# A change to a kernel

A Trainium2 kernel in Tile. Each change is traced through the code before it is run; then its result is given, and at the end why.

## The inputs

From the reference program:

~~~python
D_MODEL = 1024
BATCH = 1
SEQ = 4096
DEPTH = 1
MIX_WIDTH = D_MODEL
A_WIDTH = MIX_WIDTH // 2
A_HEADS = 4
A_HEAD_DIM = A_WIDTH // A_HEADS
CHUNK = 128
CONV_K = 5
B_WIDTH = MIX_WIDTH - A_WIDTH
B_HEAD_DIM = 64
B_Q_HEADS = B_WIDTH // B_HEAD_DIM
B_KV_HEADS = 2
Q_PER_KV = B_Q_HEADS // B_KV_HEADS
WINDOW = 128
BLOCK = 128
N_BUCKETS = 32
MAX_DISTANCE = 128
EPS = 1e-6
NEG_INF = -1e30
IN_COLS = (2 * A_WIDTH + A_WIDTH + A_WIDTH + A_WIDTH + 4 * A_HEADS
           + B_WIDTH + 2 * B_KV_HEADS * B_HEAD_DIM + B_WIDTH)
kernel_name = 'hybrid_mlstm_swa_parallel_heads'
_drawn_inputs = setup_inputs
def setup_inputs(seed: int = 0) -> dict:
    key = jax.random.key(seed)
    ks = jax.random.split(key, 12)
    f32 = jnp.float32
    x = jax.random.normal(ks[0], (BATCH, SEQ, D_MODEL), f32)
    norm_w = 1.0 + 0.02 * jax.random.normal(ks[1], (DEPTH, D_MODEL), f32)
    w_in = jax.random.normal(ks[2], (DEPTH, D_MODEL, IN_COLS), f32) * (D_MODEL ** -0.5)
    conv_w = jax.random.normal(ks[3], (DEPTH, CONV_K, 2 * A_WIDTH), f32) * (CONV_K ** -0.5)
    conv_b = 0.02 * jax.random.normal(ks[4], (DEPTH, 2 * A_WIDTH), f32)
    ig_b = 0.1 * jax.random.normal(ks[5], (DEPTH, 2 * A_HEADS), f32)
    fg_b = (jnp.tile(jnp.linspace(3.0, 6.0, A_HEADS, dtype=f32), 2)[None, :]
            + 0.1 * jax.random.normal(ks[6], (DEPTH, 2 * A_HEADS), f32))
    gate_b = jnp.concatenate([ig_b, fg_b], axis=-1)
    mhn_w = 1.0 + 0.02 * jax.random.normal(ks[7], (DEPTH, A_WIDTH), f32)
    sink = 0.5 * jax.random.normal(ks[8], (DEPTH, B_Q_HEADS), f32)
    rel_bias = 0.5 * jax.random.normal(ks[9], (N_BUCKETS, B_Q_HEADS), f32)
    w_out = jax.random.normal(ks[10], (DEPTH, MIX_WIDTH, D_MODEL), f32) * (MIX_WIDTH ** -0.5)
    final_norm_w = 1.0 + 0.02 * jax.random.normal(ks[11], (D_MODEL,), f32)
    return {'x': x, 'norm_w': norm_w, 'w_in': w_in, 'conv_w': conv_w, 'conv_b': conv_b,
            'gate_b': gate_b, 'mhn_w': mhn_w, 'sink': sink, 'rel_bias': rel_bias,
            'w_out': w_out, 'final_norm_w': final_norm_w}
def setup_inputs(seed=0):
    import zlib
    import numpy as np
    out = dict(_drawn_inputs(seed))
    spreads = {}
    factors = {'norm_w': 3.337,
     'conv_b': 46.183,
     'mhn_w': 23.536,
     'sink': 64.0,
     'rel_bias': 3.081,
     'final_norm_w': 8.004}
    for name, (base, spread) in spreads.items():
        noise = np.random.default_rng([zlib.crc32(name.encode()), seed]).standard_normal(out[name].shape)
        drawn = base * np.exp(spread * noise) if base else spread * noise
        out[name] = jnp.asarray(drawn.astype(out[name].dtype))
    for name, factor in factors.items():
        out[name] = (out[name] * factor).astype(out[name].dtype)
    return out
~~~

## The kernel

This version passes the check below. Parts that the changes do not touch are left out, as marked.

~~~python
import math
from contextlib import ExitStack
import numpy as np
import concourse.bass as bass
import concourse.tile as tile
from concourse import mybir
from concourse.masks import make_identity
F32 = mybir.dt.float32
F32R = mybir.dt.float32r
BF16 = mybir.dt.bfloat16
AF = mybir.ActivationFunctionType
ALU = mybir.AluOpType
PSUM = bass.MemoryType.PSUM
DRAM = bass.MemoryType.DRAM
S = 4096
D = 1024
KT = 8
NH = 4
NCH = 32
EPS = 1e-6
BIG = 1e30
EV = 400
BUCKET_STARTS = [0, 1, 2, 3, 4, 5, 6, 7, 8, 12, 16, 23, 32, 46, 64, 91]
def f32(ap):
    return ap.bitcast(F32)
class Ctx:
    pass
def setup(nc, tc, A, es):
    c = Ctx()
    c.nc, c.tc, c.A, c.es = nc, tc, A, es
    c.cp = es.enter_context(tc.tile_pool(name="const", bufs=1))
    c.wp = es.enter_context(tc.tile_pool(name="wgt", bufs=12))
# ... lines 33 to 39 stand in the diff
    def psum(nb):
        if c.psum_es is not None:
            c.psum_es.close()
        c.psum_es = ExitStack()
        c.nb = nb
        pp.append(c.psum_es.enter_context(tc.tile_pool(name=f"psum{len(pp)}", bufs=1, space=PSUM, reuse_waits="tile")))
    c.psum = psum
    psum(nb)
    c.xT_d = dp.tile([KT // 2, 128, 4, S], F32, name="xT_d")
    c.at_d = dp.tile([NCH, 128, 512], F32, name="at_d")
    c.bv_d = dp.tile([8, 32, 512], F32, name="bv_d")
    c.m_d = dp.tile([2, NCH, NH, 128], F32, name="m_d")
    c.w_d = dp.tile([2, NCH, NH, 128], F32, name="w_d")
    c.q_d = dp.tile([NCH, 128, 512], F32, name="q_d")
    c.k_d = dp.tile([NCH, 128, 512], F32, name="k_d")
    c.kf_d = dp.tile([NCH, 128, 516], F32, name="kf_d")
    c.v_d = dp.tile([NCH, 128, 516], F32, name="v_d")
    c.cb_d = dp.tile([NCH, 128, 516], F32, name="cb_d")
    c.rs_d = dp.tile([16, 256], F32, name="rs_d")
    c.r_d = dp.tile([NCH, 2, 4, 128], F32, name="r_d")
    c.bt_d = dp.tile([4, 128, 2, 512], F32, name="bt_d")
    c.y_d = dp.tile([NCH, 128, KT, 128], F32, name="y_d")
    c.xo_d = dp.tile([NCH // 2, 2, 128, 4, 256], F32, name="xo_d")
    c.x0_d = dp.tile([2, 2, 128, 4, 256], F32, name="x0_d")
    c.wt_d = dp.tile([7, 2, 128, 2, 2, 512], F32, name="wt_d")
    c.ident = c.cp.tile([128, 128], F32, name="ident")
    make_identity(nc, c.ident)
    c.nw = c.cp.tile([128, KT], F32, name="nw")
    c.nhalf = c.cp.tile([128, 4], F32, name="nhalf")
    nc.gpsimd.memset(c.nhalf, -0.5)
    c.gbias = c.wp.tile([128, 512 + 4 * 320], F32, tag="w8", name="G")
    G = c.gbias[:, 0:512].rearrange("p (a b h n) -> p a b h n", a=2, b=2, h=NH)
    c.GI, c.GF = G[:, 0], G[:, 1]
    c.R = c.cp.tile([128, NCH, 2, 4], F32, name="R")
    c.dup = c.cp.tile([128, 4, 2, 128], F32R, tag="td", name="dup")
    return c
def xtile(c, shape, dt, name):
    return c.xp.tile(shape, dt, tag="x4", name=name)
def wtile(c, shape, name):
    return c.wp.tile(shape, F32R, tag="w8", name=name)
def stage(c, src, nk, ncol, name):
    st = xtile(c, [128, nk, ncol], F32, name)
    c.nc.sync.dma_start(st, src)
    return st
def load_split(c, dst_h, dst_l, src, k0, nk, ncol, name, scales=None, st=None):
    nc = c.nc
    st = stage(c, src, nk, ncol, name) if st is None else st
    for k in range(nk):
        s = (c.nw if scales is None else scales)[:, k0 + k:k0 + k + 1]
        nc.scalar.activation(dst_h[:, k, :], st[:, k, :], AF.Copy, scale=s)
        nc.vector.scalar_tensor_tensor(dst_l[:, k, :], st[:, k, :], s, f32(dst_h[:, k, :]),
                                       ALU.mult, ALU.subtract)
def win_src(c, k0, nk, c0, ncol):
    return c.A["w_in"][k0 * 128:(k0 + nk) * 128, c0:c0 + ncol].rearrange("(k p) n -> p k n", p=128)
def behind(c, ins):
    return c.tc.issue_after(ins.ins) if ins is not None else ExitStack()
def cost(w, f):
    f.cost = w
    return f
def interleave(fill, pieces):
    cum = np.cumsum([0.0] + [getattr(f, "cost", 1.0) for f in fill])
    done = 0
    for i, p in enumerate(pieces):
        while done < len(fill) and cum[done + 1] <= cum[-1] * i / len(pieces) + 1e-6:
            fill[done]()
            done += 1
        p()
    for f in fill[done:]:
        f()
def place(fill, pieces):
    cum = np.cumsum([0.0] + [getattr(f, "cost", 1.0) for f in fill])
    done = 0
    for at, p in sorted(pieces, key=lambda z: z[0]):
        while done < len(fill) and cum[done + 1] <= cum[-1] * at + 1e-6:
            fill[done]()
            done += 1
        p()
    for f in fill[done:]:
        f()
def three_k(nc, out, ops, first, last):
# ... lines 120 to 126 left out
def pass1(c):
    nc, tc, A = c.nc, c.tc, c.A
    NB = 16
    with ExitStack() as es:
# ... lines 131 to 196 left out
        def norm_rows(b, after=None):
# ... lines 198 to 210 left out
        def spread(b):
# ... lines 212 to 214 left out
            if b == 3:
                ps = c.ps("b", [128, 256], "rsp")
                for i in range(2):
                    nc.tensor.matmul(ps[:, i * 128:i * 128 + 128], RS3[0][:, i:i + 1].broadcast_to([128, 128]), c.ident,
                                     start=True, stop=True)
                LAST["rsb"] = nc.scalar.copy(RSB[b], ps)
# ... lines 221 to 285 left out
        def bias_tables():
            bps = c.ps("c", [128, 512], "bps")
# ... lines 288 to 304 left out
        KK, Q, V, XT, ST = {}, {}, {}, {}, {}
        def att_a(sl, g):
# ... lines 307 to 314 left out
            lo, hi = max(jl, 64 * half), min(jr, 320 + 64 * half)
            if g == 0:
                ST[sl] = []
            ps = ST[sl]
            ng, rs = c.NG[:, kv, n, :], c.R[:, n, kv, :]
            sp = c.ps("a", [128, 384], f"sp{sl}_{g}")
            qt = qb[kv * 2 + m][:, qc // 64 + half].rearrange("p z q -> p (z q)")
            for z in range(2):
                nc.tensor.matmul(sp[:, lo:hi], qt, kk[:, kv, z, col - 128 + lo:col - 128 + hi],
                                 start=(z == 0), stop=(z == 1))
            s = SB[(2 * sl + m) % 6][:, 256 * half + lo:256 * half + hi]
            nc.vector.tensor_tensor_reduce(out=s, in0=sp[:, lo:hi],
                                           in1=bias[0][:, kv * 2 + m, lo - 64 * half:hi - 64 * half],
                                           op0=ALU.add, op1=ALU.min, scale=-1.0,
                                           scalar=nsink[:, kv, half, m:m + 1], accum_out=ng[:, g:g + 1])
            ps.append(s)
            if g < 3:
                return
            for g in range(4):
                LAST["act"] = nc.scalar.activation(ps[g], ps[g], AF.Exp, scale=-1.0, bias=ng[:, g:g + 1],
                                                   accum_out=rs[:, g:g + 1])
        def sinks():
            for kv in range(2):
# ... lines 338 to 341 left out
                nc.vector.tensor_add(c.R[:, :, kv, :], c.R[:, :, kv, :], ng)
# ... lines 343 to 350 left out
        def att_t(sl, i):
            n = sl // 2
            ends = ((n > 0) * (0,) + (n < NCH - 1) * (1,))
            tp = c.ps("b", [128, 512], f"tp{sl}_{i}")
# ... lines 355 to 372 left out
        def att_o(sl, i):
            n, kv = sl // 2, sl % 2
            ends = ((n > 0) * (0,) + (n < NCH - 1) * (1,))
            if i == 0:
                OP[sl] = c.ps("c", [128, 512], f"op{sl}")
# ... lines 378 to 417 left out
        def transposes(b):
            xs = [x_in[2 * b], x_in[2 * b + 1]]
            XT[b] = []
            def unit(kk):
                tp = c.ps("pj", [128, 2, 256], f"xtp{b}_{kk}")
# ... lines 423 to 435 left out
        def kproj(b):
            R = {}
            def unit(k, j):
                if k == 0 and j == 0:
                    R["x"] = views(b)
                    R["p"] = c.ps("pj", [128, 256], f"kp{b}")
                (xh, xl), kp = R["x"], R["p"]
# ... lines 443 to 462 left out
        def vproj(b):
            R = {}
            def unit(i, k):
                n = 2 * b + i
                if k == 0:
                    R["x"] = views(b)
                    R[i] = c.ps("pj", [128, 2, 144], f"vp{n}")
                (xh, xl), vp = R["x"], R[i]
# ... lines 471 to 494 left out
        def qproj(b):
            R = {}
            Q[b] = []
            def unit(m, k, j):
                if k == 0 and j == 0:
                    R["x"] = views(b)
                    R[m] = c.ps("pj", [128, 256], f"qp{b}_{m}")
                (xh, xl), qp = R["x"], R[m]
# ... lines 503 to 538 left out
        def v2_units(ns):
            c.v2, T, R = {}, {}, {}
            def unit(n, k, j):
                if k == 0 and j == 0:
                    R[n] = c.ps("pj", [128, 512], f"v2p{n}")
# ... lines 544 to 548 left out
                nc.tensor.matmul(R[n], a, c.w2[0][k // 2][:, k % 2, m, :], start=(k == 0 and j == 0),
# ... lines 550 to 553 left out
                nc.scalar.copy(t[:, :, 0:128], R[n].rearrange("p (h d) -> p h d", h=NH))
# ... lines 555 to 683 left out
def gate2(c, wk):
    nc, tri = c.nc, c.tri
    gp = c.ps("b", [128, 4, 128], "gp")
# ... lines 687 to 701 left out
def gate3(c, wk):
    nc = c.nc
    cl, cm, a, b = c.g
    rp = c.ps("b", [1, 4, 128], "rp")
# ... lines 706 to 724 left out
def rnorm(c):
    nc = c.nc
    with behind(c, c.abv):
        nc.vector.reciprocal(c.R, c.R)
    tp = c.ps("b", [128, 2, 128], "rtp")
    for i in range(2):
        nc.tensor.transpose(tp[:, i, :], c.R[:, 16 * i:16 * i + 16].rearrange("p n a g -> p (n a g)"), c.ident)
# ... lines 732 to 735 left out
def gate4(c):
    nc = c.nc
    cl, cm, a, b, ml, dec, one = c.g
    mp = c.ps("b", [128, 4], "mp")
# ... lines 740 to 742 left out
    dp = c.ps("b", [128, 256], "dp")
# ... lines 744 to 763 left out
def gate5(c):
    nc = c.nc
    a, gt = c.g
    for i in (1, 0, 3):
        tp = c.ps("b", [128, 2, 128], f"tm{i}")
# ... lines 769 to 777 left out
def load_xt(c, b, off, name, k):
    nc = c.nc
    t0 = b * 512
    lo = max(t0 - off, 0)
    z = lo - (t0 - off)
# ... lines 783 to 785 left out
    nc.sync.dma_start(f32(t[:, :, z:]), c.xT_d[k // 2, :, 2 * (k % 2):2 * (k % 2) + 2, lo:t0 + 512])
# ... lines 787 to 791 left out
def pass2(c):
    nc, tc, A = c.nc, c.tc, c.A
    with ExitStack() as es:
# ... lines 795 to 809 left out
        nc.gpsimd.memset(C0, 0.0)
        CB, HL, XB = {NCH - 1: C0}, {}, {}
        c.late = {}
        VS, KTS, WV, KF, US = dict(c.v2), {}, {}, {}, {}
        def xv(b, k, lo, hi):
            if b < 7:
                return XB[b][k][:, 0, lo:hi], XB[b][k][:, 1, lo:hi]
            i, lo, hi = (14, lo, hi) if hi <= 258 else (15, lo - 256, hi - 256)
            t = c.x7[i][k // 2][:, k % 2]
            return t[:, 0, lo:hi], t[:, 1, lo:hi]
        def sunit(i):
            T = {}
            def load():
                T["u"] = xtile(c, [128, 4, 256], F32, f"u{i}")
                nc.gpsimd.dma_start(T["u"], c.xo_d[0, i])
            def sums():
                T["h"] = xtile(c, [128, 4, 256], F32R, f"uh{i}")
                nc.scalar.copy(T["h"], T["u"])
            def low():
                nc.gpsimd.dma_start(c.x0_d[i, 0], f32(T["h"]))
                nc.vector.tensor_tensor(out=T["u"].bitcast(F32R), in0=T["u"], in1=f32(T["h"]), op=ALU.subtract)
            return load, sums, low, lambda: nc.gpsimd.dma_start(c.x0_d[i, 1], T["u"])
        def wunit(z):
            t, g = divmod(z, 4)
            T = {}
            def store(x, a):
                nc.gpsimd.dma_start(c.wt_d[:, t // 2, :, t % 2, a, g * 128:g * 128 + 128].rearrange("i p f -> p i f"), x)
            def load():
                u = T["u"] = xtile(c, [128, 8, 128], F32, f"wu{t}_{g}")
                for k, sl in ((t, slice(0, 8, 7)), (t + 4, slice(4, 6))):
                    src = A["w_in"][k * 128:k * 128 + 128, 1536:2560].rearrange("p (e f) -> p e f", e=2)
                    nc.gpsimd.dma_start(u[:, sl, :], src[:, :, g * 128:g * 128 + 128])
            def sums():
                u = T["u"]
                for k, sl in ((t, slice(0, 8, 7)), (t + 4, slice(4, 6))):
                    nc.scalar.activation(u[:, sl, :], u[:, sl, :], AF.Copy, scale=c.nw[:, k:k + 1])
                nc.vector.tensor_sub(u[:, 2], u[:, 7], u[:, 0])
                nc.vector.tensor_sub(u[:, 1], u[:, 5], u[:, 2])
                nc.vector.tensor_sub(u[:, 3], u[:, 5], u[:, 7])
                nc.vector.tensor_sub(u[:, 6], u[:, 4], u[:, 1])
                h = T["h"] = xtile(c, [128, 7, 128], F32R, f"wh{t}_{g}")
                nc.scalar.copy(h, u[:, 0:7])
            def low():
                u, h = T["u"], T["h"]
                store(f32(h), 0)
                nc.vector.tensor_tensor(out=u[:, 0:7].bitcast(F32R), in0=u[:, 0:7], in1=f32(h), op=ALU.subtract)
            return load, sums, low, lambda: store(T["u"][:, 0:7], 1)
        def punit(b):
            T = {}
            def load():
                T["x"] = [xtile(c, [128, 4, 256], F32, f"xs{b}_{h}") for h in range(2)]
                T["r"] = xtile(c, [128, 256], F32, f"rs{b}")
                for h in range(2):
                    nc.gpsimd.dma_start(T["x"][h], A["xt"][b, :, 4 * h:4 * h + 4, :])
                nc.gpsimd.dma_start(T["r"], c.rs_d[b].partition_broadcast(128))
            def scale():
                for x in T["x"]:
                    nc.vector.tensor_tensor(out=x, in0=x, in1=T["r"].unsqueeze(1).broadcast_to([128, 4, 256]), op=ALU.mult)
            def store():
                for h in range(2):
                    nc.gpsimd.dma_start(c.xo_d[b, h], T["x"][h])
            return load, scale, lambda: block_sums(nc.vector, T["x"]), store
        UNITS = [lambda z=z: wunit(z) for z in range(16)]
        for b in range(3):
            UNITS.insert(4 * b, lambda b=b: punit(b))
        UNITS[12:12] = [lambda i=i: sunit(i) for i in range(2)]
        SIDE = {}
        def side(b):
            if not 0 < b < 7:
                return
            if b not in SIDE:
                SIDE[b] = [0, [UNITS.pop(0)() for _ in range(4 if b > 3 else 3)]]
            t = SIDE[b][0]
            SIDE[b][0] += 1
            for z, u in enumerate(SIDE[b][1]):
                for d, f in zip((0, 3, 4, 5), u):
                    if ((0, 0, 4, 6) if b > 3 else (0, 0, 3))[z] + d == t:
                        with behind(c, c.kfs):
                            f()
        def vproj(n):
            b, i = n // 4, n % 4
            def unit(k, j):
                if k == 0 and j == 0:
                    US["v", n] = c.ps("pj", [128, 512], f"v2p{n}")
                vp = US["v", n]
                h, l = xv(b, k, 2 + i * 128, 130 + i * 128)
                a, m = ((l, 0), (h, 1), (h, 0))[j]
                nc.tensor.matmul(vp, a, wv[k // 2][:, k % 2, m, :], start=(k == 0 and j == 0),
                                 stop=(k == KT - 1 and j == 2))
                if k < KT - 1 or j < 2:
                    return
                vt = c.slot([128, NH, 129], F32, f"v2_{n}")
                nc.gpsimd.memset(vt[:, :, 128:129], 1.0)
                nc.scalar.copy(vt[:, :, 0:128], vp.rearrange("p (h d) -> p h d", h=NH))
                nc.sync.dma_start(c.v_d[n], vt.rearrange("p h d -> p (h d)"))
                VS[n] = vt
            return [(lambda k=k, j=j: unit(k, j)) for k in range(KT) for j in range(3)]
        def qkproj(b, m):
            w = wk_ if m >= 4 else wq
            h = m % 4
            cs = slice(h * 128, h * 128 + 128)
            parts = ((0, 258), (258, 514)) if b == 7 else ((0, 512),)
            R = {}
            def unit(lo, hi, k, j):
                if lo == 0 and k == 0 and j == 0:
                    R["U"] = c.slot([128, 516], F32, f"U{b}_{m}")
                if k == 0 and j == 0:
                    R["p"] = c.ps("pj", [128, 512], f"up{b}_{m}_{lo}")
                up, U = R["p"], R["U"]
                xh, xl = xv(b, k, lo, hi)
                a, x = ((1, xh), (0, xl), (0, xh))[j]
                nc.tensor.matmul(up[:, 0:hi - lo], w[k // 2][:, k % 2, a, cs], x, start=(k == 0 and j == 0),
                                 stop=(k == KT - 1 and j == 2))
                if k < KT - 1 or j < 2:
                    return
                nc.scalar.copy(U[:, lo:hi], up[:, 0:hi - lo])
                if hi != parts[-1][1]:
                    return
                if m == 4 and b:
                    HL[b] = wk.tile([128, 8, 4], F32, tag="hl", bufs=2, name=f"hl{b}")
                if b == 7:
                    nc.gpsimd.memset(U[:, 514:516], 0.0)
                else:
                    nc.gpsimd.tensor_copy(U[:, 512:516], HL[b + 1][:, m, :])
                if b:
                    nc.gpsimd.tensor_copy(HL[b][:, m, :], U[:, 0:4])
                cm = (h + 4) if m >= 4 else h
                acc = c.slot([128, 512], F32, f"qk{b}_{m}")
                c.ucopy = nc.scalar.activation(acc, U[:, 0:512], AF.Identity, bias=cb[:, cm:cm + 1], scale=cw[:, cm, 0:1])
                for t in range(1, 5):
                    nc.vector.scalar_tensor_tensor(acc, U[:, t:t + 512], cw[:, cm, t:t + 1], acc, ALU.mult, ALU.add)
                def finish():
                    th = c.slot([128, 512], F32, f"th{b}_{m}")
                    c.qth = nc.scalar.activation(th, acc, AF.Tanh)
                    nc.vector.scalar_tensor_tensor(acc, th, 1.0, acc, ALU.add, ALU.mult)
                    dst = c.k_d if m >= 4 else c.q_d
                    q = nc.gpsimd if b == 7 and m < 4 else nc.sync
                    q.dma_start(dst[4 * b:4 * b + 4, :, h * 128:h * 128 + 128].rearrange("n p t -> p n t"),
                                      acc.rearrange("p (n t) -> p n t", n=4))
                    if m >= 4:
                        KTS[b, h] = acc
                if m > 3 or m in (0, 3) and b:
                    c.late[m] = finish
                else:
                    finish()
            return [[[(lambda z=z: unit(*z)) for z in [(lo, hi, k, j) for j in range(3)]] for k in range(KT)]
                    for lo, hi in parts]
        def flat(parts):
            return [u for p in parts for k in p for u in k]
        def last_two(b):
            p2, p3 = qkproj(b, 2), qkproj(b, 3)
            out = flat(p2[:-1]) + flat(p3[:-1])
            for k in range(KT):
                out += p2[-1][k] + p3[-1][k]
                out.append(cost(0.0, lambda k=k: XB.setdefault(b - 1, []).append(load_xt(c, b - 1, 2, "xb", k))))
            return out
        def last_three():
            ps = [qkproj(7, m) for m in (1, 2, 3)]
            xb = lambda k: cost(0.0, lambda: XB.setdefault(6, []).append(load_xt(c, 6, 2, "xb", k)))
            out = [u for p in ps for u in flat(p[:-1])]
            out += [xb(k) for k in range(4)]
            for k in range(KT):
                out += [u for p in ps for u in p[-1][k]]
                if k % 2:
                    out.append(xb(4 + k // 2))
            return out
        def ktp(b, h):
            acc = KTS[b, h]
            tp = c.ps("b", [128, 4, 128], f"ktp{b}_{h}")
            for i in range(4):
                nc.tensor.transpose(tp[:, i, :], acc[:, i * 128:i * 128 + 128], c.ident)
            kt = [c.slot([128, 4, 128], F32R, f"kt{b}_{h}_{z}") for z in range(2)]
            c.kta = nc.scalar.copy(kt[0], tp)
            c.ktv = nc.vector.tensor_sub(kt[1], tp, f32(kt[0]))
            KTS[b, h] = kt
        def weigh(n):
            wh = xtile(c, [128, NH, 2, 129], F32R, f"wvh{n}")
            wl = xtile(c, [128, NH, 2, 129], F32R, f"wvl{n}")
            raw = xtile(c, [128, NH, 2, 129], F32, f"wvr{n}")
            for d in range(2):
                cc = n if d == 0 else NCH - 1 - n
                wcol = c.TM[:, 1, d, :].rearrange("p (h n) -> p h n", h=NH)[:, :, cc:cc + 1]
                (nc.gpsimd if d == 0 else nc.vector).tensor_tensor(
                    out=raw[:, :, d, :], in0=VS[n], in1=wcol.broadcast_to([128, NH, 129]), op=ALU.mult)
            nc.scalar.copy(wh, raw)
            nc.vector.tensor_sub(wl, raw, f32(wh))
            WV[n] = wh, wl
        def kvmm(n, hh):
            b, i = n // 4, n % 4
            C = CB[n]
            if hh == 0:
# ... lines 1001 to 1010 left out
            kv = c.ps("ab"[hh % 2], [128, 2, 129], f"kv{n}_{hh}")
# ... lines 1012 to 1138 left out
def gate_stream(c):
# ... lines 1140 to 1158 left out
    def pair(j):
# ... lines 1160 to 1194 left out
        def mm(i, k, a):
            if k == 0 and a == 0:
                P[i] = c.ps("pj", [128, 512], f"P{j}_{i}")
# ... lines 1198 to 1232 left out
def zunits(c, tiles, b, pairs=True):
# ... lines 1234 to 1236 left out
    R, nxt = {}, []
    def unit(pr, k, i):
        if k == 0:
            R[i] = c.ps("pk" if b and pr else "pj", [128, 512], f"zbp{b}_{2 * pr + i}")
        ps = R[i]
        g = 2 * pr + i
        w = wb[k // 2][:, k % 2, :, g * 128:g * 128 + 128]
        three_k(nc, ps, (w[:, 0, :], w[:, 1, :], xT[k][:, 0, :], xT[k][:, 1, :]), k == 0, k == KT - 1)
# ... lines 1245 to 1249 left out
        t, at = tiles(f"{b}_{g}")
        nc.sync.dma_start(at, c.at_d[4 * b:4 * b + 4, :, g * 128:g * 128 + 128].rearrange("n p t -> p n t"))
        tv = t.rearrange("p n t -> p (n t)")
        nc.scalar.activation(tv, ps, AF.Tanh, scale=0.5)
        nc.vector.scalar_tensor_tensor(tv, tv, 1.0, ps, ALU.add, ALU.mult)
# ... lines 1255 to 1261 left out
def pass3(c):
    nc, tc, A = c.nc, c.tc, c.A
    with ExitStack() as es:
        wk = c.p23
        c.psum({"pj": 3, "n": 2, "c": 1})
# ... lines 1267 to 1288 left out
        def scores(n):
            L = Ls[n]
            e = L["e"]
            sp = c.ps("c", [128, NH, 128], f"S{n}")
# ... lines 1293 to 1306 left out
        def heads(n, h):
            L, C = Ls[n], Ls[n]["cc"]
            i = h % 2
            if i == 0:
                NUM[n, h // 2] = c.ps("n", [128, 2, 512], f"num{n}_{h}")
# ... lines 1312 to 1346 left out
        def yout(n):
            hs = HS.pop(n)
            yp = c.ps("pj", [128, NH, 128], f"yp{n}")
# ... lines 1350 to 1442 left out
class OutPair:
# ... lines 1444 to 1498 left out
    def product(self, i, mid=None):
# ... lines 1500 to 1502 left out
        for lo, hi in ((0, 256), (256, 512)) if split else ((0, 512),):
            p = self.b[lo] = c.ps("pk" if i in (1, 3, 6) else "pj", [128, 512], f"o{i}_{j}_{lo}")[:, 0:hi - lo]
            for k in range(4):
                for z, m in ((1, 0), (0, 1), (0, 0)):
                    nc.tensor.matmul(p, a[:, z, k, :], w[k // 2][:, k % 2, m, lo:hi],
# ... lines 1508 to 1511 left out
    def evict(self, i, split):
# ... lines 1513 to 1519 left out
        if self.xl:
# ... lines 1521 to 1538 left out
            else:
                for lo in (0, 256):
                    self.dve = nc.vector.tensor_add(x21[:, lo:lo + 256], b[lo], x21[:, lo:lo + 256])
                    if lo == 0:
# ... lines 1543 to 1560 left out
def tail(c):
    nc, tc, A = c.nc, c.tc, c.A
    c.psum({"pk": 3, "pj": 5})
# ... lines 1564 to 1636 left out
        after = OutPair(c, wk, 1)
# ... lines 1638 to 1718 left out
~~~

## The check

Each version is built for the chip and then run in the instruction-level simulator with its race detector on. The run must end, and the outputs must be finite and agree with the reference within bounds. A version can fail by a data race, a semaphore race, a deadlock, NaN or inf, wrong values, a read of memory that it has not written, or a refusal by the build. The simulator fills memory that was never written with NaN and refuses most reads of bytes that still belong to an earlier tile. Tile gives a tile its slot at its first write; tiles of one tag take their slots in the order in which the code first writes them, while other ready work may be reordered; a deadlock over slots is found when the kernel is built. The race detector takes semaphore waits and drains, with what follows from them, as order. Queue order serves between TensorE's matmuls and transposes, except in the row-tile case below; on another engine it does not order a compute instruction's write after an earlier compute instruction's read, whatever the distance. It also counts as data races, when nothing orders them, two engines on one PSUM bank and 32-partition quadrant, reads included; two matmuls from different row tiles of one tiling mode into one bank and quadrant; and two Pool instructions in which different Q7 cores both read or both write the same 16 partitions, the cores being counted from each operand's start partition. A wait on an engine's compute instruction covers its earlier compute instructions. Most reads of SBUF or PSUM bytes last written under another tensor's name are refused, padding included.

## Change 1, to the kernel above

~~~diff
--- before.py
+++ after.py
@@ -33,7 +33,7 @@
     c.xp = es.enter_context(tc.tile_pool(name="xbuf", bufs=14))
     dp = es.enter_context(tc.tile_pool(name="dram", bufs=1, space=DRAM))
     pp = []
-    nb = {"pj": 3, "a": 2, "b": 2, "c": 1}
+    nb = {"pj": 2, "a": 2, "b": 2, "c": 2}
     c.ps = lambda tag, shape, name: pp[-1].tile(shape, F32, tag=tag, bufs=c.nb[tag], name=name)
     c.nb = nb
     c.psum_es = None
~~~

### Trace

1. There is one hunk. It alters `nb = {"pj": 3, "a": 2, "b": 2, "c": 1}` to `{"pj": 2, "a": 2, "b": 2, "c": 2}`. It touches the PSUM pool tags `pj` (three slots to two) and `c` (one to two). No shape, index, semaphore or SBUF pool changes. `c.ps` reads the count through `bufs=c.nb[tag]`.

2. Does PSUM still fit? Each tile pads to one bank of 2 KiB. The largest printed shape, `[128, 512]` F32, is 2048 bytes, and `[128, 2, 256]` is the same. Before: 3+2+2+1 = 8 banks. After: 2+2+2+2 = 8 banks. The Trainium skill's PSUM page gives 8 banks per partition, so the space closes.

3. Where does this dict apply? `psum(nb)` runs in `setup`. `pass3` opens `{"pj": 3, "n": 2, "c": 1}` and `tail` opens `{"pk": 3, "pj": 5}`, neither altered. Pass 1 uses tags pj, a, b, c. The printed part of `pass2` has no `c.psum` call and uses `pj`, `a`, `b`; lines 795 to 809 are left out, so it is taken as running under the new dict.

4. Tag `c` with two slots: `bps`, then `op{sl}` tiles. First writes now alternate between two banks, so op1 can start while op0 is being read. Can that clash? The tiles occupy different banks, and a reuse two tiles later waits on the release of the older tile. Extra slots only remove waits that were about slot reuse; true dependencies are tracked per tile.

5. Tag `pj` in pass 1. `kproj` holds one `kp`; `vproj` opens `R[i]` at `k == 0`; `qproj` opens `R[m]` per m; each `xtp` is one tile; `v2_units` opens `R[n]` per n. The printed units do not fix their final list order, since the return lines are left out. None of the printed matmuls of one accumulator takes input from another open accumulator's later tile.

6. Tag `pj` in pass 2, `last_two`. `p2[-1][k] + p3[-1][k]` opens two accumulators, up{b}_2 and up{b}_3. Two slots hold both. If an interleaved piece opens a `v2p`, it waits until one is copied out.

7. `last_three` is the hard place. `for k in range(KT): out += [u for p in ps for u in p[-1][k]]` with m = 1, 2, 3 opens up7_1_258, up7_2_258 and up7_3_258 at k = 0. Only two slots exist. The third's first matmul needs a slot, and the first's slot frees only after `nc.scalar.copy(U[:, lo:hi], ...)` at k = 7, written later in the code. Is that a cycle?

8. It would be one if the TensorE order were the code order. But, data dependencies and orders set by hand apart, only first writes within a tag are held to code order; other ready work may move. The k = 1 to 7 matmuls of m = 1 are not first writes, and they read `w[k // 2]` and `c.x7`.

9. Could streamed operands close the loop? For b = 7, `xv` returns `c.x7[i][k // 2]`. The same list is swept by several m, so k = 7 does not need k = 0 to be freed by m = 3. The weights are likewise indexed whole. The loads `xb(k)` fill `XB[6]`, which no b = 7 matmul reads; if they wait for x4 slots, up7_1 does not wait for them.

10. Does the copy out need a new slot? U7_1, U7_2 and U7_3 get slots at their first write, in part 0, because `R["U"]` is created at `lo == 0` and `flat(p[:-1])` precedes the loop. So the copy at hi = 514 writes a held tile, and the bank frees before `acc` needs a slot. m = 1 finishes, m = 3 starts, m = 2 frees the next bank. A `v2p` comes after up7_3 and takes that bank. No edge returns to m = 1.

11. Values: each accumulator begins with `start=(k == 0 and j == 0)` in its own bank, and reordering between accumulators leaves each sum's own order. The PSUM page's hazard of two groups open in one bank does not arise, since two live tiles have separate banks.

12. `gate_stream` and `zunits` at b = 0 also open `pj` tiles, up to two visible in `zunits` (`i` per pair). The loop of `P[i]` in `pair` is left out, so its count cannot be established.

13. Weighing: the riskiest point is three open accumulators over two slots in `last_three`. It closes by the U tiles already held and the resident `c.x7`, leaving only serialisation. Were some unseen place to close a cycle, a build deadlock would be the first failure. The forecast is a pass, probably slower at that point.

Verdict before the run: it passes the check (chance of passing: 71 in 100).

### Result

The version deadlocked.

~~~text
DeadlockException: Deadlock detected!
Tile up7_3_258_8847 (needed by I-8848, InstMatmult from kernel.py::921) is waiting for a slot of tag 'pj' of pool 'psum0' (bufs=2); all of that tag's slots are held by up7_1_258_8839, up7_2_258_8843.
Tile wvr28_8879 (needed by I-8880, InstTensorTensor from kernel.py::992) is waiting for a slot of tag 'x4' of pool 'xbuf' (bufs=14); all of that tag's slots are held by v2t29_7987, wvh29_8802, wvh30_8738, wvl29_8803, wvl30_8739, xT15_0_6784, xT15_1_6811, xT15_2_6843, xT15_3_6885, xb6_0_8825, xb6_1_8827, xb6_2_8829, xb6_3_8831, xb6_4_8873.
If the tiles on a line above must be live at the same time, raise bufs= for their tag or give some of them another tag.
  line 1715, in kernel: with tile.TileContext(nc, schedule_with_timeline_sim=True) as tc:
~~~

## Why change 1 failed

Another version passed the same check. Against the failing version:

~~~diff
--- before.py
+++ after.py
@@ -890,7 +890,7 @@
             b, i = n // 4, n % 4
             def unit(k, j):
                 if k == 0 and j == 0:
-                    US["v", n] = c.ps("pj", [128, 512], f"v2p{n}")
+                    US["v", n] = c.ps("c" if n % 2 else "pj", [128, 512], f"v2p{n}")
                 vp = US["v", n]
                 h, l = xv(b, k, 2 + i * 128, 130 + i * 128)
                 a, m = ((l, 0), (h, 1), (h, 0))[j]
@@ -914,7 +914,7 @@
                 if lo == 0 and k == 0 and j == 0:
                     R["U"] = c.slot([128, 516], F32, f"U{b}_{m}")
                 if k == 0 and j == 0:
-                    R["p"] = c.ps("pj", [128, 512], f"up{b}_{m}_{lo}")
+                    R["p"] = c.ps("c" if m == 3 else "pj", [128, 512], f"up{b}_{m}_{lo}")
                 up, U = R["p"], R["U"]
                 xh, xl = xv(b, k, lo, hi)
                 a, x = ((1, xh), (0, xl), (0, xh))[j]
~~~

`last_three` emits `out += [u for p in ps for u in p[-1][k]]` for m = 1, 2, 3. At k = 0 this opens three `pj` accumulators, all live until their k = 7 `nc.scalar.copy`. The ids agree: up7_1_258_8839, up7_2_258_8843 and up7_3_258_8847 stand four apart, a tile and its three matmuls each. `"pj": 2` gives two slots, so I-8848 waits, and both holders need k = 1 to 7 matmuls written after I-8848. The passing kernel's third `pj` slot protected these lines.

The rule, two slots for three tiles that must be live together, comes from code and message. Why the holders' later matmuls were not taken first is not shown; likely TensorE work was not moved past I-8848. xb6_4_8873, listed after the k = 1 units, does hold its slot, so other work passed.

The second line is likely a consequence: wvr28 lacks an `x4` slot among 14 held, four being xT15 tiles, which pending last-part matmuls likely read, and others wvh/wvl of 29 and 30, likely waiting on `kvmm`.

The repair line `c.ps("c" if m == 3 else "pj", ...)` puts the third accumulator in `c`, leaving two in `pj`. It cures the shortage that the message names. The other hunk moves the odd-`n` `v2p` tiles to `c` as well; the run does not separate the two hunks.

On a chip. The build stops while the instructions are being ordered, so no program exists and nothing reaches a chip.

The trace in hindsight. Step 7 found the exact place and count; step 8 dismissed it. It said "only first writes within a tag are held to code order; other ready work may move", and read "may" as a promise that the builder would take up7_1's k = 1 to 7 matmuls before I-8848. Nothing printed guarantees that. Demand was readable beforehand: three groups interleaved by k over two slots, each freed only at k = 7, where the passing kernel had exactly three.

Steps 9 and 10 then tested only operands and `U` slots. Step 9 looked at `xb(k)` alone and never asked what else occupied the 14 `x4` slots; the pending matmuls likely also keep the xT15 tiles held, and `weigh` needs three more `x4` tiles per n. Step 13's "leaving only serialisation" rested on step 8, and so did step 10's "m = 1 finishes, m = 3 starts" and "No edge returns to m = 1". Step 6 leaned on the same reading: a `v2p` that "waits until one is copied out" is harmless only if the later matmuls of the open groups are taken past it, which nothing printed guarantees. Step 2's "largest printed shape" is false: `heads` prints `c.ps("n", [128, 2, 512], ...)`, 4096 bytes or two banks, but that tile belongs to the pool that `pass3` opens for itself. The bank sum in step 2 and the values argument in step 11 stand.

To carry over. When a change lowers a PSUM tag's slot count, count the accumulators an interleaved loop keeps open before its first eviction. If they exceed the slots, do not count on the builder reordering later matmuls to free one.
